# Two transformer layers with token mixing and 32 routed experts

A Trainium2 kernel in Tile, and a series of changes to it. Each change is traced through the code, then its result is given.

The kernel runs two layers; in each, a mixer is followed by `moe`, which runs 32 experts with `CAP` = 96 token slots per expert. `pump` prefetches fp32 weights into the seven `R` slots, and ScalarE and VectorE split those of `w_in`, `w_out` and the experts into scaled fp16 halves in `G` tiles, except for half of each down weight, which stays fp32 as a "native" raw. TensorE accumulates the products in `P` tiles, while GpSimd gathers token rows from `hs` and adds expert outputs to `xs` by indirect DMA. The last expert is added to the latent tiles `xl` on chip, and `overflow_blocks` handles experts with more than 96 tokens inside an `If`. Tile derives the semaphores from the accesses, and each tag's slots pass from tile to tile in first-write order.

## The inputs

The reference program's inputs, by name, type and shape:

~~~text
x: float32 [1, 512, 1024]
c: float32 [1, 1024]
ctx: float32 [1, 256, 1024]
c_ctx: float32 [1024]
ada_w: float32 [2, 1024, 6144]
ada_b: float32 [2, 6144]
norm1_g: float32 [2, 1024]
w_in: float32 [2, 1024, 2560]
decay_fwd: float32 [2, 4]
decay_bwd: float32 [2, 4]
pool_w: float32 [2, 4, 128, 128]
pool_scale: float32 [2, 512]
w_out: float32 [2, 1024, 1024]
norm2_g: float32 [2, 1024]
router_g_w: float32 [2, 1024, 4]
router_g_b: float32 [2, 4]
router_e_w: float32 [2, 1024, 32]
router_e_b: float32 [2, 32]
exp_w_gate: float32 [2, 32, 1024, 512]
exp_w_up: float32 [2, 32, 1024, 512]
exp_w_down: float32 [2, 32, 512, 1024]
final_norm_g: float32 [1024]
~~~

## The kernel

This version passes the check below. Parts that the changes do not touch are left out, as marked.

~~~python
import math
from contextlib import ExitStack
import concourse.bass as bass
import concourse.tile as tile
from concourse import mybir
from concourse._compat import with_exitstack
F32 = mybir.dt.float32
F16 = mybir.dt.float16
BF16 = mybir.dt.bfloat16
I32 = mybir.dt.int32
U32 = mybir.dt.uint32
AF = mybir.ActivationFunctionType
ALU = mybir.AluOpType
AX = mybir.AxisListType
ET = mybir.EngineType
D = 1024
NLAT = 512
NCTX = 256
DEPTH = 2
H = 4
KC = 8
NE = 32
FF = 512
CAP = 96
WS = 64.0
IWS = 1.0 / WS
VS = 1024.0
EPS = 1e-6
KSC = 128.0 ** -0.5
WINS = (2, 4, 8, 16)
NG = 14
NR = 7
CF0 = 522
ADA_PE = [0, 1, 2, 3, 4, 4, 6, 6, 8, 8, 10, 12, 12, 14, 16, 18]
ADA_DVE = [5, 7, 9, 11, 13, 15, 17, 18]
@with_exitstack
def kernel_body(ctx: ExitStack, tc: tile.TileContext, a: dict, out: bass.AP):
    nc = tc.nc
    pc = ctx.enter_context(tc.tile_pool(name="const", bufs=1))
    pg = ctx.enter_context(tc.tile_pool(name="g", bufs=NG))
    prw = ctx.enter_context(tc.tile_pool(name="r", bufs=NR))
    pw = ctx.enter_context(tc.tile_pool(name="w", bufs=10))
    ps_ = ctx.enter_context(tc.tile_pool(name="s", bufs=6))
    pp = ctx.enter_context(tc.tile_pool(name="p", bufs=8, space=bass.MemoryType.PSUM))
    pd = ctx.enter_context(tc.tile_pool(name="d", bufs=1, space=bass.MemoryType.DRAM))
    ctx.enter_context(tc.manual_schedule())
    def G(shape, dt, name):
        return pg.tile(shape, dt, name=name, tag="G")
    def R(shape, dt, name):
        return prw.tile(shape, dt, name=name, tag="R")
    def W(shape, dt, name="wt"):
        return pw.tile(shape, dt, name=name, tag="W")
    def S(shape, dt=F32, name="st"):
        return ps_.tile(shape, dt, name=name, tag="S")
    def P(shape, name="pt"):
        return pp.tile(shape, F32, name=name, tag="P")
    V, A, Q, T = nc.vector, nc.scalar, nc.gpsimd, nc.tensor
    modr = [pd.tile([6, 2, D], F32, name=f"modr{l}") for l in range(DEPTH)]
    xs = [pd.tile([6 * 128, D], F32, name=f"xs{l}") for l in range(DEPTH)]
    hs = [pd.tile([(6 - 2 * l) * 128, 2 * D], F16, name=f"hs{l}") for l in range(DEPTH)]
    items = []
    def ada_item(l, s, c):
        if s == 0:
            return ("ada", l, s, c), a["ada0"][l, c], [128, 4, 512]
        return ("ada", l, s, c), a["ada_w"][l, :, 2048:4096].rearrange("(p c) f -> p c f", c=KC)[:, c, :], [128, 2048]
    def mod_item(l, sec, q):
        return ("mod", l, sec, q), a["ada_w"][l, :, sec * D:(sec + 1) * D].rearrange(
            "(p c) f -> p c f", c=KC)[:, 2 * q:2 * q + 2, :], [128, 2, D]
    def win_item(l, g, hf):
        return ("win", l, g, hf), a["w_in"][l, g, hf * 512:(hf + 1) * 512, :].rearrange(
            "(c p) f -> p c f", p=128), [128, 4, 512]
    def wout_item(l, n, hf):
        return ("wout", l, n, hf), a["w_out"][l, hf * 512:(hf + 1) * 512, n * 512:(n + 1) * 512].rearrange(
            "(c p) f -> p c f", p=128), [128, 4, 512]
    def exp_item(l, e, m, hf):
        if m < 2:
            src = a[("exp_w_gate", "exp_w_up")[m]][l, e, hf * 512:(hf + 1) * 512, :].rearrange(
                "(p c) f -> p c f", c=4)
            return ("exp", l, e, m, hf), src, [128, 4, 512]
        src = a["exp_w_down"][l, e, hf * 256:(hf + 1) * 256, :].rearrange("(c p) f -> p c f", p=128)
        return ("exp", l, e, m, hf), src, [128, 2, 1024]
    MATS = [4, 0, 1, 2, 3]
# ... lines 83 to 112 left out
    def pump():
        while st["nl"] < len(items) and st["nl"] - st["ng"] < st["depth"]:
            key, src, shape = items[st["nl"]]
            t = R(shape, F32, "raw")
            nc.sync.dma_start(out=t, in_=src)
            raws[key] = t
            st["nl"] += 1
    def get(*key):
        assert items[st["ng"]][0] == key, (items[st["ng"]][0], key)
        if key not in raws:
            st["depth"] = max(st["depth"], 1)
            pump()
        t = raws.pop(key)
        st["ng"] += 1
        return t
    cf = pc.tile([128, a["cf"].shape[1]], F32, name="cf")
    cvt = pc.tile([128, 80], F32, name="cv")
# ... lines 130 to 132 left out
    sel = pc.tile([128, KC, 32], F32, name="sel")
    x_src = a["x"][0]
    c_src = a["ctx"][0]
    def x_tile_src(i):
        return x_src[i * 128:(i + 1) * 128, :] if i < 4 else c_src[(i - 4) * 128:(i - 3) * 128, :]
# ... lines 138 to 147 left out
    def cslice(n):
        nonlocal o_
        r = cf[:, o_:o_ + n]
        o_ += n
        return r
# ... lines 153 to 165 left out
    par = pc.tile([128, a["par"].shape[1]], F32, name="par")
# ... lines 167 to 171 left out
    ones_c = pc.tile([128, 1], F32, name="ones_c")
    V.memset(ones_c, 1.0 / 128.0)
    mhalf = pc.tile([128, 8], F32, name="mhalf")
    V.memset(mhalf, -0.5)
    ones32 = pc.tile([128, 32], F32, name="ones32")
    V.memset(ones32, 1.0)
    ones16 = pc.tile([128, 128], F16, name="ones16")
    V.memset(ones16, 1.0)
    tri16 = pc.tile([128, 128], F16, name="tri16")
    ident16 = pc.tile([128, 128], F16, name="ident16")
    zero16 = pc.tile([1, 128], F16, name="zero16")
    V.memset(zero16, 0.0)
    dpos = pc.tile([128, 128], F32, name="dpos")
    dneg = pc.tile([128, 128], F32, name="dneg")
    lg = pc.tile([128, 16], F32, name="lg")
    nlg = pc.tile([128, 16], F32, name="nlg")
    lg128 = pc.tile([128, 16], F32, name="lg128")
    cdec = pc.tile([128, 16], F32, name="cdec")
    kdec = pc.tile([128, 16], F32, name="kdec")
    def decay_tables():
        lgx = pc.tile([128, 4, 16], F32, name="lgx")
# ... lines 193 to 215 left out
    abT = [pc.tile([128, 16, 2], F32, name=f"abT{l}") for l in range(DEPTH)]
# ... lines 217 to 247 left out
    def expert_order(bt, lo, hi):
        bp = W([128, 512], F32, "adap")
        V.tensor_copy(bp[lo:hi].rearrange("q (c p) -> q p c", c=4), bt[lo:hi].rearrange("q (p c) -> q p c", c=4))
        return bp
# ... lines 252 to 325 left out
    def mod_rows(l, sec, nv=2, tmp_=True):
        t = (R if tmp_ else G)([128, nv, D], F32, "modrow")
        nc.scalar.dma_start(out=t, in_=modr[l][sec, 0:nv].unsqueeze(0).to_broadcast([128, nv, D]))
        return t
    rwa = pc.tile([128, 2, KC, 36], F32, name="rwa")
    rba = pc.tile([128, 2, 36], F32, name="rba")
    def rms(xin, eng=None):
        sq = W([128, D], BF16, "sqj")
        ss = S([128, 1], F32, "ss")
        A.activation(sq, xin, AF.Square, accum_out=ss)
        (eng or V).tensor_scalar(ss, ss, 1.0 / D, EPS, op0=ALU.mult, op1=ALU.add)
        Q.tensor_tensor(ss, ss, mhalf[:, 0:1], op=ALU.pow)
        return ss
    def conv_half(t, hi, lo):
        A.activation(hi, t, AF.Copy, scale=WS)
        V.scalar_tensor_tensor(lo, t, WS, hi, op0=ALU.mult, op1=ALU.subtract)
    convs = {}
    def conv_w(kind, l, g, hf):
        if hf == 0:
            convs[kind, l, g] = (G([128, KC, 512], F16, "whi"), G([128, KC, 512], F16, "wlo"))
        hi, lo = convs[kind, l, g]
        t = get(kind, l, g, hf)
        conv_half(t, hi[:, 4 * hf:4 * hf + 4, :], lo[:, 4 * hf:4 * hf + 4, :])
        pump()
    def mm3(o, lh, ll, rh, rl, first, last):
        T.matmul(o, lhsT=lh, rhs=rh, start=first, stop=False)
        T.matmul(o, lhsT=lh, rhs=rl, start=False, stop=False)
        T.matmul(o, lhsT=ll, rhs=rh, start=False, stop=last)
    def split(hi, lo, src, eng=None):
        A.activation(hi, src, AF.Copy)
        (eng or V).tensor_tensor(lo, src, hi, op=ALU.subtract)
    SEGS = ((0, 0, 4), (1, 4, 2))
    def x_transpose(xtiles, v, chunks, dst):
        nt = SEGS[v][2]
        pts = [P([128, 512], "xT") for _ in chunks]
        for i in range(nt):
            for pt, c in zip(pts, chunks):
                T.transpose(pt[:, i * 128:(i + 1) * 128],
                            xtiles[i // 2][:, i % 2, c * 128:(c + 1) * 128], ident)
        for pt, c in zip(pts, chunks):
            A.copy(dst[c // 4][:, c % 4, :nt * 128] if v == 0 else dst[0][:, c, :], pt[:, :nt * 128])
    def alloc_hT():
        return (G([128, KC, 512], F16, "hTh"), G([128, KC, 512], F16, "hTl"), G([128, 2, KC, 256], F16, "hTc"))
    mod_pend = []
    def mod_flush(keep=0):
        while len(mod_pend) > keep:
            lo, tmp, hi, eng = mod_pend.pop(0)
            eng.tensor_tensor(lo, tmp, hi, op=ALU.subtract)
# ... lines 374 to 402 left out
    def norm_in_place(xtiles, eng=None):
        late = None
        for i in range(2 * len(xtiles)):
            xx = xtiles[i // 2][:, i % 2, :]
            ss = rms(xx, eng)
            if late:
                (eng or V).tensor_scalar(late[0], late[0], late[1], None, op0=ALU.mult)
            late = xx, ss
        (eng or V).tensor_scalar(late[0], late[0], late[1], None, op0=ALU.mult)
    def proj_T(hT, wt, col, do_ctx=True, do_lat=True):
        hTh, hTl, hTc = hT
        hi, lo = wt
# ... lines 415 to 424 left out
        return pl, pcx
    def pool_lat(hT, wt, pls, chunks, groups=range(4)):
        hi, lo = wt
        for c in chunks:
            for g in groups:
                sl = slice(g * 128, (g + 1) * 128)
                mm3(pls[g], hi[:, c, sl], lo[:, c, sl], hT[0][:, c, :], hT[1][:, c, :], c == 0, c == KC - 1)
    def proj_v(hT, wt, vt):
        hTh, hTl, hTc = hT
        hi, lo = wt
# ... lines 435 to 455 left out
    def mix_dst(mix, ch, t0, n):
        mh, ml, mc = mix
        if t0 == 0:
            return mh[:, ch, :], ml[:, ch, :]
        return mc[:, 0, ch, :], mc[:, 1, ch, :]
    def r3(x):
        return x.rearrange("p (t d) -> p t d", d=128)
# ... lines 463 to 598 left out
    def pool_mm(pf, mix, pwt):
        l, g, cur, streams = pf
        for o, n, _, t0 in streams:
            pq = P([128, 512], "pq")
            T.matmul(pq[:, :n], lhsT=pwt[:, g, :], rhs=cur[:, o:o + n], start=True, stop=True)
            tmp = W([128, 512], F32, "pqs")
            V.tensor_scalar(tmp[:, :n], pq[:, :n], psc[:, l, g:g + 1], None, op0=ALU.mult)
            hi, lo = mix_dst(mix, 4 + g, t0, n)
            split(hi, lo, tmp[:, :n], Q)
# ... lines 608 to 637 left out
        def pool_step(h, sub):
            if h == 0:
                if backs:
                    pool_mm(backs.pop(0), mix, pwt)
                k = sub + (3 if ctx_out else 2)
                if k < 4:
                    fronts[k](pcs[k])
# ... lines 645 to 683 left out
    def out_and_route(l, mix, job, nt):
# ... lines 685 to 693 left out
        XS = {}
# ... lines 695 to 707 left out
        def load_x(j):
            xx = G([128, 2, D], F32, "xr")
            src = (x_src, c_src)[j // 2][(j % 2) * 256:(j % 2) * 256 + 256, :] if l == 0 else \
                xs[0][j * 256:(j + 1) * 256, :]
            nc.sync.dma_start(out=xx, in_=src.rearrange("(t p) d -> p t d", p=128))
            XS[j] = xx
        def resid(i, n, eng):
            v = 0 if i < 4 else 1
            pyt = pys.pop((i, n))[0]
            xx = XS[i // 2][:, i % 2, :]
            tmp = W([128, 512], F32, "ytmp")
            V.tensor_tensor(tmp, pyt, rows[0][:, v, n * 512:(n + 1) * 512], op=ALU.mult)
            eng.tensor_tensor(xx[:, n * 512:(n + 1) * 512], xx[:, n * 512:(n + 1) * 512], tmp, op=ALU.add)
# ... lines 721 to 748 left out
        def store_rows(i):
            nc.sync.dma_start(out=hs[l][i * 128:(i + 1) * 128, :].rearrange("p (r d) -> p r d", r=2),
                              in_=h2[i // 2][:, :, i % 2, :])
        def square(i):
            xx = XS[i // 2][:, i % 2, :]
            ssx[i] = rms(xx)
            nc.scalar.dma_start(out=xs[l][i * 128:(i + 1) * 128, :], in_=xx)
        def rt_tr(i, qs):
            for q in qs:
# ... lines 758 to 763 left out
                hb_t[i, q] = hb
        def rt_mm(i, wait=False):
            v = 0 if i < 4 else 1
            pr = P([128, 512], "prl")
# ... lines 768 to 770 left out
            prs[i] = pr
            if not wait:
                rt_logits(i)
        prs = {}
        def rt_logits(i):
            V.scalar_tensor_tensor(rt.L[:, i, 0:36], prs.pop(i)[:, 0:36], ssx[i], rba[:, 0 if i < 4 else 1, :],
                                   op0=ALU.mult, op1=ALU.add)
        rcol = []
        lows = []
        def router_load():
            t = W([128, 128], F32, "rcol")
            for s_ in range(2):
                for v in range(nv):
                    o = (s_ * nv + v) * KC
                    nc.scalar.dma_start(out=t[o:o + KC, :], in_=modr[l][1 + s_, v].rearrange("(c p) -> c p", p=128))
            rcol.append(t)
        def router_cols():
            n = 2 * nv * KC
            pt = P([128, 512], "rcp")
            T.transpose(pt[:, 0:n], rcol[0][0:n, :], ident[0:n, 0:n])
            ab = W([128, 2, nv, KC], F32, "rab")
            V.tensor_copy(ab.rearrange("p s v c -> p (s v c)"), pt[:, 0:n])
            rcol[0] = ab
# ... lines 794 to 802 left out
        def load_rows(v):
            if v == 0:
                rows.append(R([128, nv, D], F32, "modrow"))
                nc.scalar.dma_start(out=rows[0], in_=modr[l][0, 0:nv].unsqueeze(0).to_broadcast([128, nv, D]))
            t = R([128, 2, D], F32, "modrow")
            (nc.sync if v else nc.scalar).dma_start(out=t, in_=modr[l][4:6, v].unsqueeze(0).to_broadcast([128, 2, D]))
            rows.append(t)
# ... lines 810 to 886 left out
        rt_mm(i, True)
        rt.positions(0, i)
        rt_logits(i)
        pe = W([128, nt, CAP], F16, "pe")
        rt.choose(i, [lambda j=j: make_sel(pe, rt.posm[:, :, 0:1], (j,), V) for j in range(i)])
        g0 = gather_first(h2, pe, nt, range(2))
        low = norm2(i, True)
        rt.positions(i, nt)
        make_sel(pe, rt.posm[:, :, 0:1], (i,), V)
        low()
        store_rows(i)
        g0 += gather_first(h2, pe, nt, range(2, 4))
        conv_lo(lows.pop())
        return h2, rt, (pe, g0)
    class Route:
        def __init__(self, l, nt):
# ... lines 903 to 906 left out
            self.ix = W([128, nt, 16], U32, "rix")
            self.oh = W([128, nt, 32], F16, "roh")
            self.v4 = pc.tile([128, nt, 32, 4], F16, name=f"rv{l}", tag="rv")
            self.posm = pc.tile([128, nt, 32], F32, name=f"rp{l}", tag="rp")
            self.ov = pc.tile([128, 6, 32], F32, name=f"ov{l}", tag="ov")
            self.si = pc.tile([128, 32], I32, name=f"si{l}", tag="si")
            self.sv = pc.tile([128, 2, 32], F32, name=f"sv{l}", tag="sv")
            self.novi = pc.tile([1, 1], I32, name=f"nov{l}")
        def choose(self, i, between=()):
            t, L, ix = self.tmp[:, i], self.L[:, i], self.ix[:, i]
            g8, e8, em, pen, o1 = t[:, 40:48], t[:, 48:56], t[:, 56:88], t[:, 88:120], t[:, 120:152]
            gf, ef = t[:, 216:217], t[:, 217:219]
            between = list(between)
            def gap():
                if between:
                    between.pop(0)()
            V.max(g8, L[:, 32:40])
            gap()
            V.max_index(ix[:, 0:8], g8, L[:, 32:40])
            gap()
            V.tensor_copy(gf, ix[:, 0:1])
            gap()
            V.tensor_scalar(pen, iotg, gf, -1e30, op0=ALU.not_equal, op1=ALU.mult)
            gap()
            V.tensor_tensor(em, L[:, 0:32], pen, op=ALU.add)
            gap()
            V.max(e8, em)
            gap()
            V.max_index(ix[:, 8:16], e8, em)
            V.tensor_copy(ef, ix[:, 8:10])
            V.tensor_scalar(o1, iot32, ef[:, 0:1], None, op0=ALU.is_equal)
            V.scalar_tensor_tensor(self.oh[:, i], iot32, ef[:, 1:2], o1, op0=ALU.is_equal, op1=ALU.add)
        def positions(self, i0, i1):
            nt, oh = i1 - i0, self.oh
            pos = P([128, 512], "pos")[:, 0:nt * 32].rearrange("p (t e) -> p t e", e=32)
            for i in range(i0, i1):
                for j in range(i + 1):
                    T.matmul(pos[:, i - i0, :], lhsT=(tri16 if j == i else ones16), rhs=oh[:, j, :],
                             start=(j == 0), stop=(j == i))
            V.scalar_tensor_tensor(self.posm[:, i0:i1], pos, 1.0, oh[:, i0:i1], op0=ALU.add, op1=ALU.mult)
        def slots(self):
# ... lines 948 to 965 left out
            V.tensor_scalar(dead, t, 0.5, 8192.0, op0=ALU.is_lt, op1=ALU.mult)
            V.scalar_tensor_tensor(self.si[0:CAP], t, -1.0, dead, op0=ALU.add, op1=ALU.add)
            if nt > 4:
                V.tensor_scalar(self.sv[0:CAP, 1], t, NLAT + 0.5, None, op0=ALU.is_gt)
        def table(self, rs, n):
            nt = self.nt
            pt = P([128, 512], "ptab")[0:CAP, 0:n]
            for k in range(2):
                for i in range(nt):
                    T.matmul(pt, lhsT=self.ph[k][:, i, :], rhs=rs[k][:, i],
                             start=(k == i == 0), stop=(k == 1 and i == nt - 1))
            return pt
        def values(self):
            nt, tmp, oh, v4 = self.nt, self.tmp, self.oh, self.v4
            g0, o1, o2, tv = tmp[:, :, 56:60], tmp[:, :, 120:152], tmp[:, :, 152:184], tmp[:, :, 184:216]
            gs, w1, w2, ex = (tmp[:, :, 220 + i] for i in range(4))
            def bc(x, n=32):
                return x.unsqueeze(2).to_broadcast([128, nt, n])
            V.tensor_tensor(g0, self.L[:, :, 32:36], bc(tmp[:, :, 40], 4), op=ALU.subtract)
            V.tensor_tensor(ex, tmp[:, :, 49], tmp[:, :, 48], op=ALU.subtract)
            A.activation(g0, g0, AF.Exp)
            A.activation(ex, ex, AF.Exp)
            V.tensor_tensor(v4[:, :, :, 0], oh, bc(tokv[:, 0:nt]), op=ALU.mult)
            V.tensor_reduce(gs, g0, axis=AX.X, op=ALU.add)
            V.tensor_scalar(w1, ex, 1.0, None, op0=ALU.add)
            V.reciprocal(gs, gs)
            V.reciprocal(w1, w1)
            V.tensor_tensor(w1, w1, gs, op=ALU.mult)
            V.tensor_tensor(w2, w1, ex, op=ALU.mult)
            rs = []
            for k, (o, w) in enumerate(((o1, w1), (o2, w2))):
                V.scalar_tensor_tensor(tv, o, VS, bc(w), op0=ALU.mult, op1=ALU.mult)
                rs.append(W([128, nt, 3, 32], F16, "rwt"))
                for q in range(3):
                    V.tensor_copy(rs[k][:, :, q], tv)
                    if q < 2:
                        V.tensor_tensor(tv, tv, rs[k][:, :, q], op=ALU.subtract)
            for q in range(3):
                V.tensor_tensor(v4[:, :, :, q + 1], rs[0][:, :, q], rs[1][:, :, q], op=ALU.add)
            pt = self.table(rs, 96)
            t = W([128, 96], F32, "tw")[0:CAP]
            V.tensor_copy(t, pt)
            V.tensor_tensor(t[:, 0:32], t[:, 0:32], t[:, 32:64], op=ALU.add)
            V.tensor_tensor(t[:, 0:32], t[:, 0:32], t[:, 64:96], op=ALU.add)
            V.tensor_scalar(self.sv[0:CAP, 0], t[:, 0:32], IWS / VS, None, op0=ALU.mult)
        def overflow(self):
            nt = self.nt
            cnt = P([128, 512], "cnt")[:, 0:32]
            for j in range(nt):
                T.matmul(cnt, lhsT=ones16, rhs=self.oh[:, j, :], start=(j == 0), stop=(j == nt - 1))
            ov = self.ov
            nb, cu, cv_ = ov[:, 0], ov[:, 1], ov[:, 2]
            V.tensor_copy(cv_, cnt)
            V.tensor_scalar(nb, cv_, float(CAP), None, op0=ALU.is_gt)
            m = 2
            while m * CAP < nt * 128:
                V.scalar_tensor_tensor(nb, cv_, float(m * CAP), nb, op0=ALU.is_gt, op1=ALU.add)
                m += 1
            src, dst = nb, cu
            for k_ in (1, 2, 4, 8, 16):
                V.tensor_copy(dst[:, 0:k_], src[:, 0:k_])
                V.tensor_tensor(dst[:, k_:], src[:, k_:], src[:, 0:32 - k_], op=ALU.add)
                src, dst = dst, (cv_ if dst is cu else cu)
            self.nb, self.cum = nb, src
            V.tensor_copy(self.novi, src[0:1, 31:32])
    def make_sel(dst, posb, tiles, eng=None):
        for i in tiles:
            (eng or Q).tensor_scalar(dst[:, i, :], iot1, posb[:, i, :], None, op0=ALU.is_equal)
    def gather_mm(h2, pe, nt, tiles, pts):
        for k, pt in pts:
            q, r = divmod(k, 2)
            for m in range(4):
                c = 4 * q + m
                for i in tiles:
                    T.matmul(pt[:, m, :], lhsT=h2[i // 2][:, r, i % 2, c * 128:(c + 1) * 128],
                             rhs=pe[:, i, :], start=False, stop=(i == nt - 1 and m == 3))
    def gather_first(h2, pe, nt, ks):
        pts = [(k, P([128, 4, CAP], "pgx")) for k in ks]
        for _, pt in pts:
            T.matmul(pt.rearrange("p m n -> p (m n)"), lhsT=zero16,
                     rhs=ident16[0:1].unsqueeze(1).to_broadcast([1, 3, 128]), start=True, stop=False)
        gather_mm(h2, pe, nt, range(nt - 1), pts)
        return pts
    def gather_last(h2, pe, nt, pts):
        gather_mm(h2, pe, nt, (nt - 1,), pts)
        xh = W([128, KC, CAP], F16, "xh")
        xl = W([128, KC, CAP], F16, "xl")
        for k, pt in pts:
            A.copy((xl if k % 2 else xh)[:, 4 * (k // 2):4 * (k // 2) + 4, :], pt)
        return xh, xl
    def fetch(l, xg, si):
        Q.indirect_dma_start(
            out=xg[0:CAP], out_offset=None, in_=hs[l],
            in_offset=bass.IndirectOffsetOnAxis(ap=si, axis=0), bounds_check=(6 - 2 * l) * 128 - 1,
            oob_is_err=False)
    def turn(xg):
        out = []
        for r in range(2):
            pt = pp.tile([128, KC, CAP], F16, name="pgx", tag="P")
            for c in range(KC):
                o = r * D + c * 128
                T.transpose(pt[:, c, :], xg[0:CAP, o:o + 128], ident16[0:CAP, 0:CAP])
            out.append(pt)
        return out
    def turned(pts):
        xh = W([128, KC, CAP], F16, "xh")
        xl = W([128, KC, CAP], F16, "xl")
        V.tensor_copy(xh, pts[0])
        A.copy(xl, pts[1])
        return xh, xl
    def slot_vals(pe, v4e, nt):
        pv = P([128, 512], "psv")
        for i in range(nt):
            T.matmul(pv[0:CAP, 0:4], lhsT=pe[:, i, :], rhs=v4e(i), start=(i == 0), stop=(i == nt - 1))
        sv = S([128, 8], F32, "sv")
        si = S([128, 1], I32, "si")
        V.tensor_copy(sv[0:CAP, 0:1], pv[0:CAP, 0:1])
        V.tensor_reduce(sv[0:CAP, 1:2], pv[0:CAP, 1:4], axis=AX.X, op=ALU.add)
        V.tensor_scalar(sv[0:CAP, 1:2], sv[0:CAP, 1:2], IWS / VS, None, op0=ALU.mult)
        V.tensor_scalar(sv[0:CAP, 2:3], sv[0:CAP, 0:1], 0.5, 8192.0, op0=ALU.is_lt, op1=ALU.mult)
        V.scalar_tensor_tensor(si[0:CAP], sv[0:CAP, 0:1], -1.0, sv[0:CAP, 2:3], op0=ALU.add, op1=ALU.add)
        V.tensor_scalar(sv[0:CAP, 3:4], sv[0:CAP, 0:1], NLAT + 0.5, None, op0=ALU.is_gt)
        return sv, si
    def gate_up(w, xe, out_ps):
        hi, lo = w
        xh, xl = xe
        for f in range(4):
            sl = slice(f * 128, (f + 1) * 128)
            for c in range(KC):
                mm3(out_ps[:, f, :], hi[:, c, sl], lo[:, c, sl], xh[:, c, :], xl[:, c, :], c == 0, c == KC - 1)
    def act_gate(pg_):
        sg = W([128, 4, CAP], F32, "sg")
        A.activation(sg, pg_, AF.Silu, scale=IWS)
        return sg
    def act_mult(pu, sg):
        V.scalar_tensor_tensor(sg[:, 0:2], pu[:, 0:2], IWS, sg[:, 0:2], op0=ALU.mult, op1=ALU.mult)
        V.tensor_tensor(sg[:, 2:4], pu[:, 2:4], sg[:, 2:4], op=ALU.mult)
    def act_split(sg):
        at = W([128, 2, 2, CAP], F16, "at")
        A.copy(at[:, 0], sg[:, 0:2])
        V.tensor_tensor(at[:, 1], sg[:, 0:2], at[:, 0], op=ALU.subtract)
        return at
    def down_mm(w, raw, at, sg, n):
        hi, lo = w
        sl = slice(n * 512, (n + 1) * 512)
        pt = P([128, 512], "pdn")
        for f in range(2):
            mm3(pt[0:CAP, :], at[:, 0, f, :], at[:, 1, f, :], hi[:, f, sl], lo[:, f, sl], f == 0, False)
        for f in range(2, 4):
            T.matmul(pt[0:CAP, :], lhsT=sg[:, f, :], rhs=raw[:, f - 2, sl], start=False, stop=(f == 3))
        return pt
    def down_out(pt, wcol, yt, n):
        A.activation(yt[0:CAP, n * 512:(n + 1) * 512], pt[0:CAP, :], AF.Copy, scale=wcol)
    def gate_rows(yg, ctx, g2r, nv):
        if nv == 1:
            return [g2r[0:CAP, 0, n * 512:(n + 1) * 512] for n in range(2)]
        gn = yg[0:CAP, 1, :]
        Q.tensor_scalar(gn, g2r[0:CAP, 1, :], ctx, None, op0=ALU.mult)
        Q.tensor_tensor(gn, gn, g2r[0:CAP, 0, :], op=ALU.add)
        return [gn[:, n * 512:(n + 1) * 512] for n in range(2)]
    def scatter(l, yg, si, gs, eng):
        yt = yg[:, 0, :]
        for n in range(2):
            yn = yt[0:CAP, n * 512:(n + 1) * 512]
            eng.tensor_tensor(yn, yn, gs[n], op=ALU.mult)
        scatter_rows(l, yg, si)
    def scatter_rows(l, yg, si):
        Q.indirect_dma_start(
            out=xs[l], out_offset=bass.IndirectOffsetOnAxis(ap=si, axis=0),
            in_=yg[0:CAP, 0, :], in_offset=None, bounds_check=6 * 128 - 1, oob_is_err=False,
            compute_op=ALU.add)
    natives = {}
    def new_conv(l, e, m):
        if m == 2:
            t = G([128, 2, 2, 1024], F16, "wd")
            convs[l, e, m] = (t[:, 0], t[:, 1])
            return
        convs[l, e, m] = (G([128, KC, 512], F16, "whi"), G([128, KC, 512], F16, "wlo"))
    def conv_e(l, e, m, hf):
        if hf == 0:
            new_conv(l, e, m)
        hi, lo = convs[l, e, m]
        t = get("exp", l, e, m, hf)
        k_ = 4 if m < 2 else 2
        conv_half(t, hi[:, k_ * hf:k_ * hf + k_, :], lo[:, k_ * hf:k_ * hf + k_, :])
        pump()
    def conv_hi(l, e, m, hf):
        k_ = 4 if m < 2 else 2
        sl = slice(k_ * hf, k_ * hf + k_)
        hi, lo = convs[l, e, m]
        t = get("exp", l, e, m, hf)
        A.activation(hi[:, sl, :], t, AF.Copy, scale=WS)
        return lo[:, sl, :], t, hi[:, sl, :]
    def conv_lo(low):
        lo, t, hi = low
        V.scalar_tensor_tensor(lo, t, WS, hi, op0=ALU.mult, op1=ALU.subtract)
        pump()
    def moe(l, h2, rt, pe0, nt, post_load=None):
        nv = 2 if nt > 4 else 1
        posm, v4 = rt.posm, rt.v4
        def overflow_blocks():
# ... lines 1167 to 1169 left out
            bc = pc.tile([128, 6], F32, name=f"bc{l}")
            eix = pc.tile([1, 1], I32, name=f"eix{l}")
            V.memset(bc[:, 0:1], -1.0)
            with tc.If(nov > 0):
                with tc.For_i(0, nov) as _i:
                    V.tensor_scalar(bc[:, 0:1], bc[:, 0:1], 1.0, None, op0=ALU.add)
                    cmp, eq = rt.ov[:, 3], rt.ov[:, 4]
                    V.tensor_scalar(cmp, rt.cum, bc[:, 0:1], None, op0=ALU.is_le)
                    V.tensor_reduce(bc[:, 1:2], cmp, axis=AX.X, op=ALU.add)
                    V.tensor_tensor(cmp, cmp, rt.nb, op=ALU.mult)
                    V.tensor_reduce(bc[:, 2:3], cmp, axis=AX.X, op=ALU.add)
                    V.tensor_tensor(bc[:, 3:4], bc[:, 0:1], bc[:, 2:3], op=ALU.subtract)
                    V.tensor_scalar(bc[:, 3:4], bc[:, 3:4], 1.0, float(CAP), op0=ALU.add, op1=ALU.mult)
                    V.tensor_scalar(eq, iot32, bc[:, 1:2], None, op0=ALU.is_equal)
                    V.tensor_copy(eix, bc[0:1, 1:2])
                    _, ev = nc.values_load_multi_w_load_instructions(
                        eix[0:1, 0:1], engines=[ET.SP], min_val=0, max_val=NE - 1)
                    ev = ev[0]
                    eqb = eq.unsqueeze(1).to_broadcast([128, nt, 32])
                    wt = W([128, 512], F32, "pm2")
                    pm = wt[:, 0:nt * 32].rearrange("p (t e) -> p t e", e=32)
                    pb, vf = wt[:, 256:256 + nt].unsqueeze(2), wt[:, 264:264 + nt]
                    V.tensor_tensor(pm, posm, eqb, op=ALU.mult)
                    V.tensor_reduce(pb[:, :, 0], pm, axis=AX.X, op=ALU.add)
                    V.tensor_scalar(pb[:, :, 0], pb[:, :, 0], bc[:, 3:4], None, op0=ALU.subtract)
                    vb = W([128, nt, 4], F16, "vb2")
                    for q in range(4):
                        V.tensor_tensor(pm, v4[:, :, :, q], eqb, op=ALU.mult)
                        V.tensor_reduce(vf, pm, axis=AX.X, op=ALU.add)
                        V.tensor_copy(vb[:, :, q], vf)
                    pe = W([128, nt, CAP], F16, "pe")
                    make_sel(pe, pb, range(nt))
                    sv, si = slot_vals(pe, lambda i: vb[:, i, :], nt)
                    fetch(l, xg[:, 0], si[0:CAP, :1])
                    xe = turned(turn(xg[:, 0]))
                    rawb = R([128, 2048], F32, "raw")
                    wb = [G([128, 4096], F16, n) for n in ("whi", "wlo")]
                    def weights(m):
                        hi, lo = (w.rearrange("p (c n) -> p c n", c=KC if m < 2 else 4) for w in wb)
                        nm = ("exp_w_gate", "exp_w_up", "exp_w_down")[m]
                        rr, k_ = (512, 4) if m < 2 else (256, 2)
                        for hf in range(2):
                            raw = rawb.rearrange("p (c n) -> p c n", c=k_)
                            nc.sync.dma_start(out=raw, in_=a[nm][l, bass.ds(ev, 1), hf * rr:(hf + 1) * rr, :].rearrange(
                                "a (p c) f -> p (a c) f" if m < 2 else "a (c p) f -> p (a c) f", p=128))
                            conv_half(raw, hi[:, k_ * hf:k_ * hf + k_, :], lo[:, k_ * hf:k_ * hf + k_, :])
                        return hi, lo
                    pgt = P([128, 4, CAP], "pgate")
                    gate_up(weights(0), xe, pgt)
                    sg = act_gate(pgt)
                    put = P([128, 4, CAP], "pup")
                    gate_up(weights(1), xe, put)
                    act_mult(put, sg)
                    V.tensor_scalar(sg[:, 2:4], sg[:, 2:4], IWS, None, op0=ALU.mult)
                    at = W([128, 2, 4, CAP], F16, "atf")
                    split(at[:, 0], at[:, 1], sg)
                    hi, lo = weights(2)
                    yg = G([128, 2, D], F32, "ye")
                    gs = gate_rows(yg, sv[0:CAP, 3:4], g2r, nv)
                    for n in range(2):
                        pt = P([128, 512], "pdn")
                        sl = slice(n * 512, (n + 1) * 512)
                        for f in range(4):
                            mm3(pt[0:CAP, :], at[:, 0, f, :], at[:, 1, f, :], hi[:, f, sl], lo[:, f, sl], f == 0, f == 3)
                        down_out(pt, sv[0:CAP, 1:2], yg[:, 0, :], n)
                    scatter(l, yg, si[0:CAP, :1], gs, V)
                load_latent(nc.gpsimd)
        xl = []
        def load_latent(eng=nc.sync):
            for i in range(4):
                eng.dma_start(out=xl[i // 2][:, i % 2, :], in_=xs[l][i * 128:(i + 1) * 128, :])
        def sel_transposed(pe):
            pt = P([128, 512], "pst")
            for i in range(4):
                T.matmul(pt[0:CAP, i * 128:(i + 1) * 128], lhsT=pe[:, i, :], rhs=ident16, start=True, stop=True)
            t = W([128, 512], F16, "selT")
            A.copy(t[0:CAP], pt[0:CAP])
            return t
        def last_down(w, raw, at, sg, yg, e, gs):
            yh = G([128, 2, D], F16, "yh")
            for n in range(2):
                sl = slice(n * 512, (n + 1) * 512)
                pt = down_mm(w, raw, at, sg, n)
                yn = yg[0:CAP, 0, sl]
                V.scalar_tensor_tensor(yn, pt[0:CAP, :], rt.sv[0:CAP, 0, e:e + 1], gs[n], op0=ALU.mult, op1=ALU.mult)
                A.activation(yh[0:CAP, 0, sl], yn, AF.Copy)
                (V if n else Q).tensor_tensor(yh[0:CAP, 1, sl], yn, yh[0:CAP, 0, sl], op=ALU.subtract)
            return yh
        def add_last(selT, yh):
            for i in range(4):
                for n in range(2):
                    sl = slice(n * 512, (n + 1) * 512)
                    pt = P([128, 512], "pcm")
                    for r in range(2):
                        T.matmul(pt, lhsT=selT[0:CAP, i * 128:(i + 1) * 128], rhs=yh[0:CAP, r, sl],
                                 start=(r == 0), stop=(r == 1))
                    xx = xl[i // 2][:, i % 2, sl]
                    V.tensor_tensor(xx, pt, xx, op=ALU.add)
        st["depth"] = NR
        lows = []
        def hi_(e, m, hf):
            if hf == 0:
                new_conv(l, e, m)
            lows.append(conv_hi(l, e, m, hf))
        def lo_():
            conv_lo(lows.pop(0))
        def native(e):
            natives[l, e] = get("exp", l, e, 2, 1)
        def weight(e):
            return rt.sv[0:CAP, 0, e:e + 1]
        def slot(e):
            return rt.si[0:CAP, e:e + 1]
        def rows_of(e):
            yg = G([128, 2, D], F32, "ye")
            return yg, gate_rows(yg, rt.sv[0:CAP, 1, e:e + 1], g2r, nv)
        xg = G([128, 2, 2 * D], F16, "xg")
        Q.memset(xg[0:CAP].bitcast(F32), 0.0)
        pe, g0 = pe0
        xe = gather_last(h2, pe, nt, g0)
        pgt = P([128, 4, CAP], "pgate")
        gate_up(convs.pop((l, 0, 0)), xe, pgt)
        rt.slots()
        for e in (1, 2):
            fetch(l, xg[:, e % 2], slot(e))
        hi_(1, 0, 1)
        sg = act_gate(pgt)
        g2r = mod_rows(l, 3, nv, False)
        if nv == 2:
            Q.tensor_tensor(g2r[:, 1, :], g2r[:, 1, :], g2r[:, 0, :], op=ALU.subtract)
        put = P([128, 4, CAP], "pup")
        gate_up(convs.pop((l, 0, 1)), xe, put)
        lo_()
        hi_(1, 1, 0)
        act_mult(put, sg)
        at = act_split(sg)
        lo_()
        rt.values()
        hi_(1, 1, 1)
        yg, gs = rows_of(0)
        w, raw = convs.pop((l, 0, 2)), natives.pop((l, 0))
        xt_ = turn(xg[:, 1])
        for n in range(2):
            pt = down_mm(w, raw, at, sg, n)
            if n == 0:
                xe = turned(xt_)
            down_out(pt, weight(0), yg[:, 0, :], n)
        lo_()
        scatter(l, yg, slot(0), gs, Q)
        pgt = P([128, 4, CAP], "pgate")
        gate_up(convs.pop((l, 1, 0)), xe, pgt)
        hi_(2, 0, 0)
        sg = act_gate(pgt)
        lo_()
        hi_(2, 0, 1)
        xt_ = turn(xg[:, 0])
        xn = turned(xt_)
        lo_()
        hi_(1, 2, 0)
        native(1)
        lo_()
        put = P([128, 4, CAP], "pup")
        gate_up(convs.pop((l, 1, 1)), xe, put)
        hi_(2, 1, 0)
        lo_()
        hi_(2, 1, 1)
        for e in (3, 4):
            fetch(l, xg[:, e % 2], slot(e))
        xe = xn
        pes = None
        for e in range(1, NE):
            nx, nx2 = e + 1 < NE, e + 2 < NE
            act_mult(put, sg)
            at = act_split(sg)
            if lows:
                lo_()
            sgd = sg
            w, raw = convs.pop((l, e, 2)), natives.pop((l, e))
            yg, gs = rows_of(e)
            if e == NE - 2:
                st["depth"] = NR - 2
            if e == NE - 4:
                pes = W([128, nt, CAP], F16, "pe")
                make_sel(pes, posm[:, :, NE - 1:NE], range(4))
            if not nx:
                break
            pgt = P([128, 4, CAP], "pgate")
            gate_up(convs.pop((l, e + 1, 0)), xe, pgt)
            if nx2:
                for hf in range(2):
                    hi_(e + 2, 0, hf)
                    lo_()
            sg = act_gate(pgt)
            hi_(e + 1, 2, 0)
            native(e + 1)
            lo_()
            pt = down_mm(w, raw, at, sgd, 0)
            down_out(pt, weight(e), yg[:, 0, :], 0)
            if nx2:
                hi_(e + 2, 1, 0)
            pt = down_mm(w, raw, at, sgd, 1)
            down_out(pt, weight(e), yg[:, 0, :], 1)
            scatter(l, yg, slot(e), gs, Q)
            if nx2:
                xn = turned(turn(xg[:, e % 2]))
                lo_()
                hi_(e + 2, 1, 1)
                if e + 4 < NE:
                    fetch(l, xg[:, e % 2], slot(e + 4))
            else:
                xl += [G([128, 2, D], F32, "xl") for _ in range(2)]
                load_latent()
                selT = sel_transposed(pes)
                if post_load:
                    post_load()
            put = P([128, 4, CAP], "pup")
            gate_up(convs.pop((l, e + 1, 1)), xe, put)
            xe = xn
            if e == 8:
                rt.overflow()
        overflow_blocks()
        if l == 0:
            st["depth"] = 4
            conv_w("win", 1, 4, 0)
            conv_w("win", 1, 4, 1)
        yh = last_down(w, raw, at, sgd, yg, NE - 1, gs)
        if l == 0:
            scatter_rows(l, yg, slot(NE - 1))
        add_last(selT, yh)
        return xl
    iot1 = pc.tile([128, CAP], F16, name="iot1")
    st["depth"] = NR
    pump()
    dtabs = decay_tables()
    next(dtabs)
    norm_in_place(xt)
    V.tensor_scalar(iot1, iot[:, 0:CAP], 1.0, None, op0=ALU.add)
# ... lines 1406 to 1412 left out
    def quarter(q):
        for c in (2 * q, 2 * q + 1):
            ada_chunk(0, 0, c)
    def columns(q):
        ada_columns()
        for c in (2 * q, 2 * q + 1):
            modulate(0, hT, xT[c // 4][:, c % 4, :], 0, c, True)
    next(dtabs, None)
    quarter(0)
    wt = convs["win", 0, 4] = (G([128, KC, 512], F16, "whi"), G([128, KC, 512], F16, "wlo"))
    raw = get("win", 0, 4, 0)
    A.activation(wt[0][:, 0:2, :], raw[:, 0:2, :], AF.Copy, scale=WS)
# ... lines 1425 to 1483 left out
    def load_fg():
        fg.append(G([128, D], F32, "fg"))
        nc.sync.dma_start(out=fg[0], in_=a["fng"].unsqueeze(0).to_broadcast([128, D]))
# ... lines 1487 to 1559 left out
def kernel(**inputs):
# ... lines 1561 to 1564 left out
    for name, arr in _arrays(inputs).items():
        arrays[f"in_{name}_dram"] = arr
        aps[name] = nc.dram_tensor(f"in_{name}_dram", arr.shape, mybir.dt.from_np(arr.dtype),
                                   kind="ExternalInput").ap()
    o = nc.dram_tensor("out_0_dram", (1, NLAT, D), F32, kind="ExternalOutput").ap()
# ... lines 1570 to 1574 left out
~~~

## The check

Each version is built for the chip and then run in the instruction-level simulator with its race detector on. The run must end, and the outputs must be finite and agree with the reference within bounds. A version can fail by a data race (a PSUM bank conflict among them), a semaphore race, a deadlock, NaN or inf, wrong values, a read of memory that it has not written, or a refusal by the build. The simulator fills memory that was never written with NaN and refuses most reads of bytes that still belong to an earlier tile. Tile gives a tile its slot at its first write; tiles of one tag take their slots in the order in which the code first writes them, while other ready work may be reordered; a deadlock over slots is found when the kernel is built.

## Change 1, to the kernel above

~~~diff
--- before.py
+++ after.py
@@ -57,7 +57,7 @@
     V, A, Q, T = nc.vector, nc.scalar, nc.gpsimd, nc.tensor
     modr = [pd.tile([6, 2, D], F32, name=f"modr{l}") for l in range(DEPTH)]
     xs = [pd.tile([6 * 128, D], F32, name=f"xs{l}") for l in range(DEPTH)]
-    hs = [pd.tile([(6 - 2 * l) * 128, 2 * D], F16, name=f"hs{l}") for l in range(DEPTH)]
+    hs = [pd.tile([6 * 128, 2 * D], F16, name=f"hs{l}") for l in range(DEPTH)]
     items = []
     def ada_item(l, s, c):
         if s == 0:
@@ -1056,8 +1056,7 @@
     def fetch(l, xg, si):
         Q.indirect_dma_start(
             out=xg[0:CAP], out_offset=None, in_=hs[l],
-            in_offset=bass.IndirectOffsetOnAxis(ap=si, axis=0), bounds_check=(6 - 2 * l) * 128 - 1,
-            oob_is_err=False)
+            in_offset=bass.IndirectOffsetOnAxis(ap=si, axis=0), bounds_check=6 * 128 - 1, oob_is_err=False)
     def turn(xg):
         out = []
         for r in range(2):
@@ -1345,8 +1344,6 @@
             sgd = sg
             w, raw = convs.pop((l, e, 2)), natives.pop((l, e))
             yg, gs = rows_of(e)
-            if e == NE - 2:
-                st["depth"] = NR - 2
             if e == NE - 4:
                 pes = W([128, nt, CAP], F16, "pe")
                 make_sel(pes, posm[:, :, NE - 1:NE], range(4))
@@ -1376,6 +1373,7 @@
                 if e + 4 < NE:
                     fetch(l, xg[:, e % 2], slot(e + 4))
             else:
+                st["depth"] = NR - 1
                 xl += [G([128, 2, D], F32, "xl") for _ in range(2)]
                 load_latent()
                 selT = sel_transposed(pes)
~~~

The change gives `hs` 768 rows and `fetch` a matching bound in both layers, and it sets the prefetch depth to `NR - 1` late in iteration `NE - 2`, replacing `NR - 2` at that iteration's start. Two things are to be checked: whether prefetched raws, the native still held and `rawb` fit the `R` slots at `overflow_blocks`, and whether every in-bounds index in layer 1 names a written `hs` row.

`pump` loads while `st["nl"] - st["ng"] < st["depth"]`, with depth `NR` = 7. In iteration `NE - 2` = 30 the first `lo_()` leaves seven raws outstanding: both halves of expert 31's down weight and five for layer 1. `hi_(e + 1, 2, 0)` and `native(e + 1)` take two; the next `lo_()` still sees depth 7 and asks for two more. `st["depth"] = NR - 1` comes later and withdraws nothing. Seven prefetched raws plus native 31 make eight tiles for seven slots.

Native 31 and six prefetched raws fill the tag; the seventh prefetch waits. Native 31 is freed by `last_down`, the six by `conv_w` and later code. These write `P` and `G` tiles whose first writes come behind those of the `overflow_blocks` body. That body needs `rawb`, an `R` tile behind the seventh prefetch. The circle is closed.

At the second place, `si` is a token number minus one, or 8191 for an empty slot, beyond 767. Layer 1's tokens number 512, so no index names rows 512–767. That holds, but the build deadlocks.

Verdict: it deadlocks.

Result: the version deadlocked.

~~~text
DeadlockException: Deadlock detected!
Tile raw_12552 (needed by I-12553, InstDMACopy from kernel.py::117) is waiting for a slot of tag 'R' of pool 'r' (bufs=7); all of that tag's slots are held by raw_12271, raw_12275, raw_12282, raw_12284, raw_12337, raw_12443, raw_12550.
If the tiles on a line above must be live at the same time, raise bufs= for their tag or give some of them another tag.
  line 1568, in kernel: with tile.TileContext(nc) as tc:
~~~

## Change 2, to the kernel above

This one passes the check and is taken as given; later changes start from it.

~~~diff
--- before.py
+++ after.py
@@ -911,6 +911,7 @@
             self.ov = pc.tile([128, 6, 32], F32, name=f"ov{l}", tag="ov")
             self.si = pc.tile([128, 32], I32, name=f"si{l}", tag="si")
             self.sv = pc.tile([128, 2, 32], F32, name=f"sv{l}", tag="sv")
+            V.memset(self.si[CAP:128], 8192)
             self.novi = pc.tile([1, 1], I32, name=f"nov{l}")
         def choose(self, i, between=()):
             t, L, ix = self.tmp[:, i], self.L[:, i], self.ix[:, i]
@@ -1055,7 +1056,7 @@
         return xh, xl
     def fetch(l, xg, si):
         Q.indirect_dma_start(
-            out=xg[0:CAP], out_offset=None, in_=hs[l],
+            out=xg, out_offset=None, in_=hs[l],
             in_offset=bass.IndirectOffsetOnAxis(ap=si, axis=0), bounds_check=(6 - 2 * l) * 128 - 1,
             oob_is_err=False)
     def turn(xg):
@@ -1132,7 +1133,7 @@
     def scatter_rows(l, yg, si):
         Q.indirect_dma_start(
             out=xs[l], out_offset=bass.IndirectOffsetOnAxis(ap=si, axis=0),
-            in_=yg[0:CAP, 0, :], in_offset=None, bounds_check=6 * 128 - 1, oob_is_err=False,
+            in_=yg[0:si.shape[0], 0, :], in_offset=None, bounds_check=6 * 128 - 1, oob_is_err=False,
             compute_op=ALU.add)
     natives = {}
     def new_conv(l, e, m):
@@ -1200,7 +1201,7 @@
                     pe = W([128, nt, CAP], F16, "pe")
                     make_sel(pe, pb, range(nt))
                     sv, si = slot_vals(pe, lambda i: vb[:, i, :], nt)
-                    fetch(l, xg[:, 0], si[0:CAP, :1])
+                    fetch(l, xg[:, 0], si[:, :1])
                     xe = turned(turn(xg[:, 0]))
                     rawb = R([128, 2048], F32, "raw")
                     wb = [G([128, 4096], F16, n) for n in ("whi", "wlo")]
@@ -1278,12 +1279,15 @@
         def weight(e):
             return rt.sv[0:CAP, 0, e:e + 1]
         def slot(e):
-            return rt.si[0:CAP, e:e + 1]
+            return rt.si[:, e:e + 1]
+        yes = [G([128, 2, D], F32, "ye") for _ in range(2)]
+        for t in yes:
+            Q.memset(t[CAP:128, 0], 0.0)
         def rows_of(e):
-            yg = G([128, 2, D], F32, "ye")
+            yg = yes[e % 2]
             return yg, gate_rows(yg, rt.sv[0:CAP, 1, e:e + 1], g2r, nv)
         xg = G([128, 2, 2 * D], F16, "xg")
-        Q.memset(xg[0:CAP].bitcast(F32), 0.0)
+        Q.memset(xg.bitcast(F32), 0.0)
         pe, g0 = pe0
         xe = gather_last(h2, pe, nt, g0)
         pgt = P([128, 4, CAP], "pgate")
~~~

## Change 3, on top of change 2

~~~diff
--- before.py
+++ after.py
@@ -986,7 +986,6 @@
             V.tensor_tensor(ex, tmp[:, :, 49], tmp[:, :, 48], op=ALU.subtract)
             A.activation(g0, g0, AF.Exp)
             A.activation(ex, ex, AF.Exp)
-            V.tensor_tensor(v4[:, :, :, 0], oh, bc(tokv[:, 0:nt]), op=ALU.mult)
             V.tensor_reduce(gs, g0, axis=AX.X, op=ALU.add)
             V.tensor_scalar(w1, ex, 1.0, None, op0=ALU.add)
             V.reciprocal(gs, gs)
@@ -1001,14 +1000,18 @@
                     V.tensor_copy(rs[k][:, :, q], tv)
                     if q < 2:
                         V.tensor_tensor(tv, tv, rs[k][:, :, q], op=ALU.subtract)
-            for q in range(3):
-                V.tensor_tensor(v4[:, :, :, q + 1], rs[0][:, :, q], rs[1][:, :, q], op=ALU.add)
+            yield
             pt = self.table(rs, 96)
             t = W([128, 96], F32, "tw")[0:CAP]
             V.tensor_copy(t, pt)
             V.tensor_tensor(t[:, 0:32], t[:, 0:32], t[:, 32:64], op=ALU.add)
             V.tensor_tensor(t[:, 0:32], t[:, 0:32], t[:, 64:96], op=ALU.add)
             V.tensor_scalar(self.sv[0:CAP, 0], t[:, 0:32], IWS / VS, None, op0=ALU.mult)
+            yield
+            V.tensor_tensor(v4[:, :, :, 0], oh, bc(tokv[:, 0:nt]), op=ALU.mult)
+            for q in range(3):
+                V.tensor_tensor(v4[:, :, :, q + 1], rs[0][:, :, q], rs[1][:, :, q], op=ALU.add)
+            yield
         def overflow(self):
             nt = self.nt
             cnt = P([128, 512], "cnt")[:, 0:32]
@@ -1080,6 +1083,7 @@
             T.matmul(pv[0:CAP, 0:4], lhsT=pe[:, i, :], rhs=v4e(i), start=(i == 0), stop=(i == nt - 1))
         sv = S([128, 8], F32, "sv")
         si = S([128, 1], I32, "si")
+        V.memset(si[CAP:128], 8192)
         V.tensor_copy(sv[0:CAP, 0:1], pv[0:CAP, 0:1])
         V.tensor_reduce(sv[0:CAP, 1:2], pv[0:CAP, 1:4], axis=AX.X, op=ALU.add)
         V.tensor_scalar(sv[0:CAP, 1:2], sv[0:CAP, 1:2], IWS / VS, None, op0=ALU.mult)
@@ -1234,7 +1238,6 @@
                             mm3(pt[0:CAP, :], at[:, 0, f, :], at[:, 1, f, :], hi[:, f, sl], lo[:, f, sl], f == 0, f == 3)
                         down_out(pt, sv[0:CAP, 1:2], yg[:, 0, :], n)
                     scatter(l, yg, si[0:CAP, :1], gs, V)
-                load_latent(nc.gpsimd)
         xl = []
         def load_latent(eng=nc.sync):
             for i in range(4):
@@ -1304,43 +1307,11 @@
         gate_up(convs.pop((l, 0, 1)), xe, put)
         lo_()
         hi_(1, 1, 0)
-        act_mult(put, sg)
-        at = act_split(sg)
+        xe = turned(turn(xg[:, 1]))
         lo_()
-        rt.values()
         hi_(1, 1, 1)
-        yg, gs = rows_of(0)
-        w, raw = convs.pop((l, 0, 2)), natives.pop((l, 0))
-        xt_ = turn(xg[:, 1])
-        for n in range(2):
-            pt = down_mm(w, raw, at, sg, n)
-            if n == 0:
-                xe = turned(xt_)
-            down_out(pt, weight(0), yg[:, 0, :], n)
-        lo_()
-        scatter(l, yg, slot(0), gs, Q)
-        pgt = P([128, 4, CAP], "pgate")
-        gate_up(convs.pop((l, 1, 0)), xe, pgt)
-        hi_(2, 0, 0)
-        sg = act_gate(pgt)
-        lo_()
-        hi_(2, 0, 1)
-        xt_ = turn(xg[:, 0])
-        xn = turned(xt_)
-        lo_()
-        hi_(1, 2, 0)
-        native(1)
-        lo_()
-        put = P([128, 4, CAP], "pup")
-        gate_up(convs.pop((l, 1, 1)), xe, put)
-        hi_(2, 1, 0)
-        lo_()
-        hi_(2, 1, 1)
-        for e in (3, 4):
-            fetch(l, xg[:, e % 2], slot(e))
-        xe = xn
-        pes = None
-        for e in range(1, NE):
+        vals = rt.values()
+        for e in range(NE):
             nx, nx2 = e + 1 < NE, e + 2 < NE
             act_mult(put, sg)
             at = act_split(sg)
@@ -1349,48 +1320,59 @@
             sgd = sg
             w, raw = convs.pop((l, e, 2)), natives.pop((l, e))
             yg, gs = rows_of(e)
-            if e == NE - 2:
+            if e == NE - 4:
                 st["depth"] = NR - 2
-            if e == NE - 4:
-                pes = W([128, nt, CAP], F16, "pe")
-                make_sel(pes, posm[:, :, NE - 1:NE], range(4))
+            if e == NE - 3:
+                overflow_blocks()
             if not nx:
                 break
+            if e == 0:
+                next(vals)
+            if e == NE - 2:
+                xl += [G([128, 2, D], F32, "xl") for _ in range(2)]
+                load_latent()
+                sels = []
+                for k in (NE - 2, NE - 1):
+                    pe = W([128, nt, CAP], F16, "pe")
+                    make_sel(pe, posm[:, :, k:k + 1], range(4), V)
+                    sels.append(sel_transposed(pe))
+                if post_load:
+                    post_load()
             pgt = P([128, 4, CAP], "pgate")
             gate_up(convs.pop((l, e + 1, 0)), xe, pgt)
             if nx2:
                 for hf in range(2):
                     hi_(e + 2, 0, hf)
                     lo_()
+                    if e == 0:
+                        next(vals)
             sg = act_gate(pgt)
             hi_(e + 1, 2, 0)
             native(e + 1)
             lo_()
-            pt = down_mm(w, raw, at, sgd, 0)
-            down_out(pt, weight(e), yg[:, 0, :], 0)
             if nx2:
+                pt = down_mm(w, raw, at, sgd, 0)
+                down_out(pt, weight(e), yg[:, 0, :], 0)
                 hi_(e + 2, 1, 0)
-            pt = down_mm(w, raw, at, sgd, 1)
-            down_out(pt, weight(e), yg[:, 0, :], 1)
-            scatter(l, yg, slot(e), gs, Q)
-            if nx2:
+                pt = down_mm(w, raw, at, sgd, 1)
+                down_out(pt, weight(e), yg[:, 0, :], 1)
+                scatter(l, yg, slot(e), gs, Q)
                 xn = turned(turn(xg[:, e % 2]))
                 lo_()
                 hi_(e + 2, 1, 1)
+                if e == 0:
+                    fetch(l, xg[:, 1], slot(3))
                 if e + 4 < NE:
                     fetch(l, xg[:, e % 2], slot(e + 4))
             else:
-                xl += [G([128, 2, D], F32, "xl") for _ in range(2)]
-                load_latent()
-                selT = sel_transposed(pes)
-                if post_load:
-                    post_load()
+                yh = last_down(w, raw, at, sgd, yg, e, gs)
+                scatter_rows(l, yg, slot(e))
             put = P([128, 4, CAP], "pup")
             gate_up(convs.pop((l, e + 1, 1)), xe, put)
             xe = xn
             if e == 8:
                 rt.overflow()
-        overflow_blocks()
+        add_last(sels[0], yh)
         if l == 0:
             st["depth"] = 4
             conv_w("win", 1, 4, 0)
@@ -1398,7 +1380,7 @@
         yh = last_down(w, raw, at, sgd, yg, NE - 1, gs)
         if l == 0:
             scatter_rows(l, yg, slot(NE - 1))
-        add_last(selT, yh)
+        add_last(sels[1], yh)
         return xl
     iot1 = pc.tile([128, CAP], F16, name="iot1")
     st["depth"] = NR
~~~

The change folds expert 0 into the loop, splits `values` into a generator, runs `overflow_blocks` at `NE - 3`, and adds the last two experts to `xl` on chip. Two things are to be checked: whether `overflow_blocks` gets its `R`, `W` and `G` slots while the loop's tiles are held, and whether `xl` counts every expert and overflow block exactly once, with `load_latent` ahead of `scatter_rows`.

At iteration `NE - 3` = 29 the block stands before `gate_up` and `down_mm`. In `R`, depth 5 since iteration 28 leaves five prefetched raws; native 29 and `rawb` make 7 of 7. In `G`, two `yes`, `xg`, `g2r`, one `wd` and expert 30's gate and up pairs make nine; `wb` and `ye` bring it to 12 of 14. In `W`, expert 29's `at` and `sg` and the `xh`, `xl` of `xe` are held. The body writes `wt`, `vb`, `pe`, `xh`, `xl`, `sg` and the `"atf"` tile. An `If` is scheduled as one discrete unit, so all seven need slots before it starts: 4 + 7 = 11 against 10.

The four are read last by `down_mm` and `gate_up` later on. Those write `P` tiles that come behind the body's own `P` tiles, so they wait for the block, and the block waits for their slots.

At the second place, `load_latent()` follows the block and expert 29's scatter and precedes `scatter_rows`; experts 30 and 31 enter `xl` only by `add_last`. The count is right, but the build deadlocks.

Verdict: it deadlocks.

Result: the version deadlocked.

~~~text
DeadlockException: Deadlock detected!
Tile pm2_12185 (needed by I-12153, BassTileConditionalBlock from kernel.py::1178) is waiting for a slot of tag 'W' of pool 'w' (bufs=10); only 4 of that tag's slots are held (by at_12128, sg_11966, xh_12021, xl_12022), but this control-flow block can't start until as many are free as its body uses.
If the tiles on a line above must be live at the same time, raise bufs= for their tag or give some of them another tag.
  line 1556, in kernel: with tile.TileContext(nc) as tc:
~~~

## Change 4, on top of change 2

~~~diff
--- before.py
+++ after.py
@@ -1080,6 +1080,7 @@
             T.matmul(pv[0:CAP, 0:4], lhsT=pe[:, i, :], rhs=v4e(i), start=(i == 0), stop=(i == nt - 1))
         sv = S([128, 8], F32, "sv")
         si = S([128, 1], I32, "si")
+        V.memset(si[CAP:128], 8192)
         V.tensor_copy(sv[0:CAP, 0:1], pv[0:CAP, 0:1])
         V.tensor_reduce(sv[0:CAP, 1:2], pv[0:CAP, 1:4], axis=AX.X, op=ALU.add)
         V.tensor_scalar(sv[0:CAP, 1:2], sv[0:CAP, 1:2], IWS / VS, None, op0=ALU.mult)
@@ -1098,21 +1099,26 @@
         sg = W([128, 4, CAP], F32, "sg")
         A.activation(sg, pg_, AF.Silu, scale=IWS)
         return sg
-    def act_mult(pu, sg):
-        V.scalar_tensor_tensor(sg[:, 0:2], pu[:, 0:2], IWS, sg[:, 0:2], op0=ALU.mult, op1=ALU.mult)
+    def act_mult(pu, sg, whole=False):
+        k_ = 4 if whole else 2
+        V.scalar_tensor_tensor(sg[:, 0:k_], pu[:, 0:k_], IWS, sg[:, 0:k_], op0=ALU.mult, op1=ALU.mult)
+        if whole:
+            return
         V.tensor_tensor(sg[:, 2:4], pu[:, 2:4], sg[:, 2:4], op=ALU.mult)
-    def act_split(sg):
-        at = W([128, 2, 2, CAP], F16, "at")
-        A.copy(at[:, 0], sg[:, 0:2])
-        V.tensor_tensor(at[:, 1], sg[:, 0:2], at[:, 0], op=ALU.subtract)
+    def act_split(sg, whole=False):
+        k_ = 4 if whole else 2
+        at = W([128, 2, k_, CAP], F16, "at")
+        A.copy(at[:, 0], sg[:, 0:k_])
+        V.tensor_tensor(at[:, 1], sg[:, 0:k_], at[:, 0], op=ALU.subtract)
         return at
     def down_mm(w, raw, at, sg, n):
         hi, lo = w
         sl = slice(n * 512, (n + 1) * 512)
         pt = P([128, 512], "pdn")
-        for f in range(2):
-            mm3(pt[0:CAP, :], at[:, 0, f, :], at[:, 1, f, :], hi[:, f, sl], lo[:, f, sl], f == 0, False)
-        for f in range(2, 4):
+        k_ = 2 if raw is not None else 4
+        for f in range(k_):
+            mm3(pt[0:CAP, :], at[:, 0, f, :], at[:, 1, f, :], hi[:, f, sl], lo[:, f, sl], f == 0, f == 3)
+        for f in range(k_, 4):
             T.matmul(pt[0:CAP, :], lhsT=sg[:, f, :], rhs=raw[:, f - 2, sl], start=False, stop=(f == 3))
         return pt
     def down_out(pt, wcol, yt, n):
@@ -1137,6 +1143,9 @@
             compute_op=ALU.add)
     natives = {}
     def new_conv(l, e, m):
+        if m == 2 and e >= NE - 2:
+            convs[l, e, m] = (G([128, 4, 1024], F16, "wdh"), G([128, 4, 1024], F16, "wdl"))
+            return
         if m == 2:
             t = G([128, 2, 2, 1024], F16, "wd")
             convs[l, e, m] = (t[:, 0], t[:, 1])
@@ -1254,11 +1263,11 @@
                 yn = yg[0:CAP, 0, sl]
                 V.scalar_tensor_tensor(yn, pt[0:CAP, :], rt.sv[0:CAP, 0, e:e + 1], gs[n], op0=ALU.mult, op1=ALU.mult)
                 A.activation(yh[0:CAP, 0, sl], yn, AF.Copy)
-                (V if n else Q).tensor_tensor(yh[0:CAP, 1, sl], yn, yh[0:CAP, 0, sl], op=ALU.subtract)
+                Q.tensor_tensor(yh[0:CAP, 1, sl], yn, yh[0:CAP, 0, sl], op=ALU.subtract)
             return yh
         def add_last(selT, yh):
-            for i in range(4):
-                for n in range(2):
+            for n in range(2):
+                for i in range(4):
                     sl = slice(n * 512, (n + 1) * 512)
                     pt = P([128, 512], "pcm")
                     for r in range(2):
@@ -1342,8 +1351,8 @@
         pes = None
         for e in range(1, NE):
             nx, nx2 = e + 1 < NE, e + 2 < NE
-            act_mult(put, sg)
-            at = act_split(sg)
+            act_mult(put, sg, e >= NE - 2)
+            at = act_split(sg, e >= NE - 2)
             if lows:
                 lo_()
             sgd = sg
~~~

The change adds a `whole` mode to the activation helpers for the last two experts, gives those experts full-size down-weight tiles, moves a subtraction in `last_down` from VectorE to GpSimd, and reorders the loops of `add_last`. Two things are to be checked: whether `sg[:, 2:4]` and the native `raw` in `down_mm` together carry the same `WS` scale as the converted half, and whether `wdh` and `wdl` fit the `G` slots at the loop's end.

`conv_hi` stores `WS` = 64 times the weight, so `put` carries a factor of 64. For the converted half, `act_mult` multiplies by `IWS`, and the scaled `hi` and `lo` bring 64 back. For the other half, `V.tensor_tensor(sg[:, 2:4], pu[:, 2:4], sg[:, 2:4], op=ALU.mult)` keeps the 64 in `sg`, because `raw` is unscaled. With `whole` set at `e >= NE - 2`, all four chunks are multiplied by `IWS` and the function returns.

The loop still calls `native(e + 1)` and pops it, so `raw is not None` and `k_` is 2 in `down_mm`. Chunks 2 and 3 are then `sg` without 64 times `raw` without 64, accumulated beside terms that carry 64. `rt.sv` later applies `IWS` to the sum. Half the down projection of experts 30 and 31 arrives at 1/64 of its size, in both layers.

At the second place, iteration 29 peaks at 13 `G` tiles: two `yes`, `xg`, `g2r`, three weight pairs, `wd`, `wdh` and `wdl`. Fourteen slots suffice, and unwritten chunks 2 and 3 of `wdh` are never read. The kernel runs through and returns wrong values.

Verdict: it gives wrong values.

Result: the version gave wrong values.

~~~text
output 0 (1, 512, 1024): relative error 2.995e-02 (under 2e-2 is asked for); farthest at (0, 300, 962): -1.3006017208099365 for -0.3316699266433716
~~~
